# A change to a kernel

A Trainium2 kernel in Tile. Each change is traced through the code before it is run; then its result is given, and at the end why.

## The inputs

From the reference program:

~~~python
D_MODEL = 1024
BATCH = 1
SEQ = 256
DEPTH = 2
CHUNK = 64
Q_BLOCK = 128
RMS_EPS = 1e-6
D_FF = 2816
POOL_WINDOWS = (2, 4, 8, 16)
POOL_GROUP = D_MODEL // 8
POOL_WIDTH = POOL_GROUP * len(POOL_WINDOWS)
FOX_HEADS = 8
FOX_HEAD_DIM = D_MODEL // (2 * FOX_HEADS)
FOX_WIDTH = FOX_HEADS * FOX_HEAD_DIM
AB_IN = POOL_WIDTH + 3 * FOX_WIDTH + FOX_HEADS
AB_MIX = POOL_WIDTH + FOX_WIDTH
MLA_HEADS = 16
MLA_NOPE = 64
MLA_ROPE = 32
MLA_V = 64
MLA_Q_LORA = 256
MLA_KV_LORA = 128
MLA_IN = MLA_Q_LORA + MLA_KV_LORA + MLA_ROPE
ROPE_THETA = 10000.0
N_EVEN = (DEPTH + 1) // 2
N_ODD = DEPTH // 2
N_A_LAYERS = DEPTH // 2
N_B_LAYERS = DEPTH - N_A_LAYERS
EPS = 1e-6
NEG = -1e30
M_HEADS = 8
M_DV = D_MODEL // M_HEADS
M_DQK = M_DV // 2
M_CHUNK = 64
N_QH = 16
N_KVH = 4
HEAD_DIM = 64
CMP_BLOCK = 32
CMP_STRIDE = 16
CMP_HIDDEN = 256
SEL_BLOCK = 64
SEL_TOPK = 16
WINDOW = 512
Q_BLOCK_2 = 64
FORCE_SCORE = 1e4
_drawn_inputs = setup_inputs
def setup_inputs(seed=0):
    out = dict(first_inputs(seed))
    for name, value in second_inputs(seed + 1).items():
        if name != "x":
            out[name + "_2"] = value
    return out
def setup_inputs(seed=0):
    import zlib
    import numpy as np
    out = dict(_drawn_inputs(seed))
    spreads = {}
    factors = {'mla_q_norm': 6.131,
     'mla_kv_norm': 4.02,
     'ffn_norm_2': 3.245,
     'a_g_head_2': 5.45,
     'kv_norm_2': 8.0,
     'cmp_pe_2': 8.0,
     'k_norm_2': 8.0,
     'b_q_norm_2': 8.0}
    for name, (base, spread) in spreads.items():
        noise = np.random.default_rng([zlib.crc32(name.encode()), seed]).standard_normal(out[name].shape)
        drawn = base * np.exp(spread * noise) if base else spread * noise
        out[name] = __import__('jax').numpy.asarray(drawn.astype(out[name].dtype))
    for name, factor in factors.items():
        out[name] = (out[name] * factor).astype(out[name].dtype)
    return out
~~~

## The kernel

This version passes the check below. Parts that the changes do not touch are left out, as marked.

~~~python
from contextlib import ExitStack
import numpy as np
import concourse.bass as bass
import concourse.tile as tile
from concourse import mybir
from concourse._compat import with_exitstack
F32 = mybir.dt.float32
F32R = mybir.dt.float32r
BF = mybir.dt.bfloat16
I32 = mybir.dt.int32
AF = mybir.ActivationFunctionType
ALU = mybir.AluOpType
AX = mybir.AxisListType
PSUM = bass.MemoryType.PSUM
P = 128
# ... lines 16 to 21 left out
EPS = 1e-6
# ... lines 23 to 51 left out
class Unit:
    def __init__(self, hi, lo, k0, n):
        self.hi, self.lo, self.k0, self.n = hi, lo, k0, n
    def at(self, k, a, b):
        o = (k - self.k0) * self.n
        return self.hi[:, o + a:o + b], self.lo[:, o + a:o + b]
class K:
    def __init__(self, tc, ctx):
        self.tc, self.nc, self.ctx = tc, tc.nc, ctx
        e = ctx.enter_context
        self.cst = e(tc.tile_pool(name="cst", bufs=1))
        self.raw = e(tc.tile_pool(name="raw", bufs=NRAW))
        self.spl = e(tc.tile_pool(name="spl", bufs=NSPL))
        self.xt = e(tc.tile_pool(name="xt", bufs=2))
        self.tmp = e(tc.tile_pool(name="tmp", bufs=2))
        self.mm = e(tc.tile_pool(name="mm", bufs=6, space=PSUM))
        self.tr = e(tc.tile_pool(name="tr", bufs=2, space=PSUM))
        self.plan, self.made = [], []
        self.used = self.freed = 0
    def mat(self, w, c0, c1, k0, k1):
        n = c1 - c0
        if (k1 - k0) * n > UNIT:
            for k in range(k0, k1, UNIT // n):
                self.mat(w, c0, c1, k, k + UNIT // n)
            return
        src = w[k0 * P:k1 * P, c0:c1].rearrange("(c p) n -> p c n", p=P)
        self.plan.append(((k1 - k0) * n, k0, n, [(lambda r: r.rearrange("p (c n) -> p c n", n=n), src)], None))
    def pump(self, n=NSPL):
        nc = self.nc
        while len(self.made) < len(self.plan) and len(self.made) < self.freed + n:
            size, k0, n, srcs, cuts = self.plan[len(self.made)]
# ... lines 83 to 91 left out
            self.made.append(Unit(hi, lo, k0, n))
    def take(self):
        self.pump()
        self.used += 1
        return self.made[self.used - 1]
    def free(self, n=None):
        self.freed = self.used if n is None else self.freed + n
        self.pump()
    def mm3(self, out, x, w, start, stop):
        mm = self.nc.tensor.matmul
        (xh, xl), (wh, wl) = x, w
        mm(out, xh, wh, start=start, stop=False)
        mm(out, xh, wl, start=False, stop=False)
        mm(out, xl, wh, start=False, stop=stop)
    def ws3(self, out, w, x, start, stop):
        mm = self.nc.tensor.matmul
        (xh, xl), (wh, wl) = x, w
        mm(out, wh, xh, start=start, stop=False)
        mm(out, wh, xl, start=False, stop=False)
        mm(out, wl, xh, start=False, stop=stop)
    def pair(self):
        return self.xt.tile([P, 8, T], F32R, name="xh"), self.xt.tile([P, 8, T], F32R, name="xl")
    def bank(self):
        return self.mm.tile([P, 512], F32, name="bank")
# ... lines 116 to 124 stand in the diff
        for it in range(3):
            o = y if it < 2 else out
            if n == 1:
                v.tensor_scalar(a, y, y, u, op0=ALU.mult, op1=ALU.mult)
                v.tensor_scalar(o, a, -1.5, y, op0=ALU.add, op1=ALU.mult)
                continue
            v.tensor_mul(a, y, y)
            v.tensor_mul(a, a, u)
            v.tensor_scalar(a, a, -1.5, None, op0=ALU.add)
            v.tensor_mul(o, a, y)
    def split(self, hi, lo, src):
        self.nc.scalar.copy(hi, src)
        self.nc.vector.tensor_sub(lo, src, hi.bitcast(F32))
    def rms(self, rs, src, n, gain=None):
        nc = self.nc
        junk = self.tmp.tile([P, D], BF, name="junk", bufs=1)
        nc.scalar.activation(junk[:, :n], src, AF.Square, accum_out=rs)
        self.rsqrt(rs, rs, 1, 1.0 / n, EPS)
# ... lines 143 to 146 left out
    def turn(self, t, q):
        nc = self.nc
        xh, xl, _, gain, _ = self.nx
        o = slice(t * P, (t + 1) * P)
        c = slice(q * 4, q * 4 + 4)
        with self.first_up():
            ps = self.tbank().rearrange("p (c n) -> p c n", c=4)
            for i in range(4):
                nc.tensor.transpose(ps[:, i, :], self.H[:, t, (q * 4 + i) * P:(q * 4 + i + 1) * P], self.ident)
            xg = self.tmp.tile([P, 4, P], F32, name="xg")
            nc.vector.tensor_mul(xg, ps, gain[:, c].unsqueeze(2).to_broadcast([P, 4, P]))
            self.split(xh[:, c, o], xl[:, c, o], xg)
    def lead(self):
# ... lines 160 to 162 left out
        xh, xl = self.pair()
        rs = self.tmp.tile([P, 2], F32, name="rs")
        self.nx = (xh, xl, rs, *self.gains.pop(0))
    def scales(self, t):
        _, _, rs, _, final = self.nx
        r = rs[:, t:t + 1]
# ... lines 169 to 176 left out
        r1 = pool.tile([P, 2], F32, name="r1", bufs=2)
        self.rms(r1[:, 0:1], h, D)
        junk = self.tmp.tile([P, D], BF, name="junk", bufs=1)
        nc.scalar.activation(junk, g, AF.Square, scale=r1[:, 0:1], accum_out=r1[:, 1:2])
        self.rsqrt(r, r1[:, 1:2], 1, 1.0 / D, EPS)
        nc.vector.tensor_mul(r, r, r1[:, 0:1])
        nc.scalar.mul(h, g, r1[:, 0:1])
    def first(self, us, dots, then=None):
        n = len(us) // 4
        with self.in_order():
            for i, u in enumerate(us):
                dots(u, 0)
                if i in (n - 1, 2 * n - 1):
                    self.turn(1, (i + 1) // n - 1)
            self.scales(1)
            for i, u in enumerate(us):
                dots(u, 1)
                self.free(1)
                if then and i == n:
                    then()
    def tail(self, us, dots, add):
        self.lead()
        with self.in_order():
            for u in us:
                for n in range(2):
                    dots(u, 0, n)
            with self.first_up():
                for n in range(2):
                    add(0, n)
                    if not self.nx:
                        self.store(0, n)
            k = len(us) - 2
            for i, u in enumerate(us[:k]):
                for n in range(2):
                    dots(u, 1, n)
                if i < 2 and self.nx:
                    self.turn(0, i)
            if self.nx:
                self.scales(0)
            for n in range(2):
                for u in us[k:]:
                    dots(u, 1, n)
                with self.first_up():
                    add(1, n)
                if not self.nx:
                    self.store(1, n)
        self.free()
# ... lines 224 to 226 left out
    def rows(self, cols, out=None):
        nc = self.nc
        ps = self.tbank()[:, :T]
        for t in range(2):
            nc.tensor.transpose(ps[:, t * P:(t + 1) * P], cols[:, t:t + 1].to_broadcast([P, P]), self.ident)
        nc.scalar.copy(out, ps[:out.shape[0]])
    def plan_ffn(self, wg, wu, wd, extra={}):
        for j in range(5):
            for w in (wg, wu):
                self.mat(w, j * 512, j * 512 + 512, 0, 8)
            if j in extra:
                extra[j]()
        for q in range(4):
            srcs = [(lambda r, z=z: r.rearrange("p (c z n) -> p c z n", z=2, n=256)[:, :, z, :],
                     w[q * 256:(q + 1) * 256, 2560:].rearrange("(c p) n -> p c n", p=P))
                    for z, w in enumerate((wg, wu))]
            self.plan.append((UNIT, q * 2, 512, srcs, None))
        self.mat(wd, 0, D, 0, 22)
    def ffn(self, hooks=None):
        nc = self.nc
        xh, xl, rs = self.nx[:3]
        tk = [slice(0, P), slice(P, T)]
        with ExitStack() as ctx:
            hp = ctx.enter_context(self.tc.tile_pool(name="hT", bufs=1))
# ... lines 251 to 253 left out
            def flush():
                for _ in range(len(late)):
                    late.pop(0)()
            def act(j, t, g, u, w):
                s = self.tmp.tile([P, 512], F32, name="sil")
                nc.scalar.activation(s[:, :w], g, AF.Silu, scale=rs[:, t:t + 1])
                nc.vector.scalar_tensor_tensor(s[:, :w], u, rs[:, t:t + 1], s[:, :w], op0=ALU.mult, op1=ALU.mult)
                def turn():
                    n = w // P
                    pt = self.tbank().rearrange("p (c n) -> p c n", c=4)
                    for c in range(n):
                        nc.tensor.transpose(pt[:, c, :], s[:, c * P:(c + 1) * P], self.ident)
                    self.split(hh[:, j * 4:j * 4 + n, tk[t]], hl[:, j * 4:j * 4 + n, tk[t]], pt[:, :n, :])
                late.append(turn)
            def dots(ps, us, t):
                for u in us:
                    for k in range(u.k0, u.k0 + 2):
                        self.mm3(ps, (xh[:, k, tk[t]], xl[:, k, tk[t]]), u.at(k, 0, 512), k == 0, k == 7)
            us = [self.take() for _ in range(4)]
            ps = [[self.bank(), self.bank()] for _ in range(2)]
            self.first(us, lambda u, t: dots(ps[0][t], [u], t))
            for _ in range(4):
                u = self.take()
                for t in range(2):
                    dots(ps[1][t], [u], t)
                self.free()
# ... lines 280 to 283 left out
            for j in range(1, 6):
                pair = []
                for _ in range(2 if j < 5 else 1):
                    ps = [self.bank(), self.bank()]
                    pair.append(ps)
                    for q in range(4):
                        u = self.take()
                        for t in range(2):
                            dots(ps[t], [u], t)
                        flush()
                        self.free()
# ... lines 295 to 301 left out
            ys = [[self.bank(), self.bank()] for _ in range(2)]
            def down(u, t, n):
                k = u.k0
                self.mm3(ys[t][n], (hh[:, k, tk[t]], hl[:, k, tk[t]]), u.at(k, n * 512, n * 512 + 512), k == 0, k == 21)
            def add(t, n):
                h = self.H[:, t, n * 512:(n + 1) * 512]
                nc.vector.scalar_tensor_tensor(h, ys[t][n], 0.5, h, op0=ALU.mult, op1=ALU.add)
            for i in range(17):
                u = self.take()
                for t in range(2):
                    for n in range(2):
                        down(u, t, n)
                if i % 4 == 1:
                    flush()
                self.free()
# ... lines 317 to 344 stand in the diff
        nc.vector.scalar_tensor_tensor(out, x, 0.0, a, op0=ALU.min, op1=ALU.subtract)
    def three(self, pool, src, sign):
        nc = self.nc
        out = pool.tile([P, T], BF, name="three")
        nc.vector.memset(out, 0.0)
        r = self.tmp.tile([P, 512], F32, name="sil")[:8].rearrange("p (a t) -> p a t", a=2)
        b = pool.tile([8, T], BF, name="threeb")
        nc.vector.tensor_scalar(r[:, 0], src, sign, None, op0=ALU.mult)
        nc.vector.tensor_copy(out[0:8], r[:, 0])
        nc.vector.tensor_sub(r[:, 1], r[:, 0], out[0:8])
# ... lines 355 to 358 left out
    def cumsum_rows(self, lf):
        nc = self.nc
        ps = self.tbank()
        tri2 = self.c[:, C_TRI:C_TRI + T]
        nc.tensor.matmul(ps[:8, :T], lf[:, 0, :], tri2, start=True, stop=False, skip_group_check=True)
        nc.tensor.matmul(ps[:8, P:T], lf[:, 1, :], tri2[:, :P], start=False, stop=True, skip_group_check=True)
        return ps[:8, :T]
    def attention(self, pool, heads, q, k, v, yh, yl, y0, mask, extra=None, scale=None, fill=None):
# ... lines 367 to 370 left out
        def logits(p):
            p0 = self.bank()[:, :T].rearrange("p (j s) -> p j s", j=2)
            p1 = self.bank().rearrange("p (j s) -> p j s", j=2)
# ... lines 374 to 381 left out
            m2 = mask.unsqueeze(1).to_broadcast([P, 2, P])
# ... lines 383 to 385 left out
        def soft(p):
            p0, p1 = S[p]
            st = pool.tile([P, 3, 4], F32, name="st", bufs=3)
            nc.vector.tensor_reduce(st[:, 0, 0:2], p0, axis=AX.X, op=ALU.max, negate=True)
            nc.vector.tensor_reduce(st[:, 0, 2:4], p1, axis=AX.X, op=ALU.max, negate=True)
            if scale is not None:
                for t in range(2):
                    nc.vector.tensor_scalar(st[:, 0, 2 * t:2 * t + 2], st[:, 0, 2 * t:2 * t + 2], scale[:, t:t + 1], None,
                                            op0=ALU.mult)
            sc = [1.0, 1.0] if scale is None else [scale[:, 0:1], scale[:, 1:2]]
            e0 = pool.tile([P, 2, P], F32, name="e0", bufs=2)
            e1 = pool.tile([P, 2, T], F32, name="e1", bufs=2)
            for j in range(2):
                nc.scalar.activation(e0[:, j], p0[:, j], AF.Exp, bias=st[:, 0, j:j + 1], scale=sc[0],
                                     accum_out=st[:, 1, j:j + 1])
                nc.scalar.activation(e1[:, j], p1[:, j], AF.Exp, bias=st[:, 0, 2 + j:3 + j], scale=sc[1],
                                     accum_out=st[:, 1, 2 + j:3 + j])
            nc.vector.reciprocal(st[:, 2], st[:, 1])
            nc.gpsimd.tensor_mul(e0, e0, st[:, 2, 0:2].unsqueeze(2).to_broadcast([P, 2, P]))
            nc.gpsimd.tensor_mul(e1, e1, st[:, 2, 2:4].unsqueeze(2).to_broadcast([P, 2, T]))
            S[p] = [e0, e1]
        def turn(p):
            e0, e1 = S[p]
            S[p] = []
            for j in range(2):
                pt = self.tbank()[:, :384]
                nc.tensor.transpose(pt[:, 0:P], e0[:, j], self.ident)
                nc.tensor.transpose(pt[:, P:T], e1[:, j, :P], self.ident)
                nc.tensor.transpose(pt[:, T:384], e1[:, j, P:], self.ident)
                et = pool.tile([P, 384], F32, name="et", bufs=3)
                (nc.vector.tensor_copy if j else nc.scalar.copy)(et, pt)
                S[p].append(et)
        def values(p):
            po = self.bank()[:, :T]
# ... lines 420 to 425 left out
            self.split(yh[:, y0 + p, :], yl[:, y0 + p, :], po)
        for s in range(pairs + 2):
# ... lines 428 to 435 left out
            if 0 <= s - 1 < pairs:
                turn(s - 1)
    def plan_fox(self, w, wp, wo):
        self.mat(w, 1536, 2056, 0, 8)
        for c in (512, 1024, 0):
            self.mat(w, c, c + 512, 0, 8)
# ... lines 442 to 444 left out
    def cols3(self, xh, xl, n, us=None, c0=0, free=True):
        us = us or [self.take() for _ in range(4)]
        for c in range(c0, c0 + n):
            ps = self.bank()[:, :T]
            for u in us:
                for k in range(u.k0, u.k0 + 2):
                    self.ws3(ps, u.at(k, c * P, c * P + P), (xh[:, k, :], xl[:, k, :]), k == 0, k == 7)
            yield c, ps
        if free:
            self.free()
    def fox(self, bias):
        nc = self.nc
        xh, xl, rs = self.nx[:3]
        with ExitStack() as ctx:
            pool = ctx.enter_context(self.tc.tile_pool(name="fox", bufs=1))
            v = pool.tile([P, 2, 512], F32, name="v")
            lf = pool.tile([P, 2, 8], F32, name="lf")
            pv = [[self.bank(), self.bank()] for _ in range(2)]
            def dots(u, t):
                k = u.k0
                for n in range(2):
# ... lines 466 to 475 stand in the diff
            qT = pool.tile([P, 4, T], F32, name="qT")
            kz = pool.tile([P, 8, T], F32, name="kz")
            nc.gpsimd.memset(kz, 0.0)
            for c, ps in self.cols3(xh, xl, 4):
                if c == 0:
                    self.rows(rs, rb)
                nc.vector.scalar_tensor_tensor(qT[:, c, :], ps, 0.125, rb, op0=ALU.mult, op1=ALU.mult)
            f3 = None
            for c, ps in self.cols3(xh, xl, 4):
                if c == 1:
                    f3 = self.three(pool, self.cumsum_rows(lf), -1.0)
# ... lines 487 to 489 left out
            yh, yl = self.pair()
# ... lines 491 to 495 left out
            nc.vector.reciprocal(inv, self.c[:, C_CNT:C_CNT + 16])
            us = [self.take() for _ in range(4)]
            def pool_in(g0):
                for g, ps in self.cols3(xh, xl, 2, us, g0, g0 == 2):
# ... lines 500 to 507 left out
                    df = self.tmp.tile([P, 512], F32, name="sil")[:, :T]
                    nc.vector.scalar_tensor_tensor(df, s[:, 16:], 1.0 / w, u[:, 16:], op0=ALU.mult, op1=ALU.subtract)
                    nc.vector.tensor_mul(df[:, :w], s[:, 16:16 + w], inv[:, :w])
                    nc.vector.tensor_sub(df[:, :w], df[:, :w], u[:, 16:16 + w])
                    self.split(yh[:, g, :], yl[:, g, :], df)
            def pooled():
                wp = self.take()
                for g in range(4):
                    ps = self.bank()[:, :T]
                    self.ws3(ps, wp.at(g, 0, P), (yh[:, g, :], yl[:, g, :]), True, True)
                    y = self.tmp.tile([P, 512], F32, name="sil")[:, :T]
                    nc.scalar.mul(y, ps, self.g[:, G_PS + g:G_PS + g + 1])
                    self.split(yh[:, g, :], yl[:, g, :], y)
                self.free()
            self.attention(
                pool, 8, lambda h, t: qT[:, h // 2, t * P:(t + 1) * P], lambda h: kz[:, h, :],
                lambda h, s: v[:, s, h * 64:h * 64 + 64], yh, yl, 4, self.mcb,
                extra=lambda h: (self.sel[:, h, :], f3), fill={0: lambda: pool_in(0), 1: lambda: pool_in(2), 3: pooled})
            self.mix_out(yh, yl)
    def plan_mla(self, w, wq, wkv, wo):
        self.mat(w, 0, 416, 0, 8)
# ... lines 529 to 540 left out
    def rope_tables(self, positions):
# ... lines 542 to 545 left out
        with self.tc.tile_pool(name="rope", bufs=1) as pool:
            pi = pool.tile([P, T], I32, name="pi")
            nc.sync.dma_start(pi, positions.to_broadcast([P, T]))
# ... lines 549 to 551 left out
            v.tensor_scalar(ang, ang, self.c[:, C_FRQ:C_FRQ + 1], None, op0=ALU.mult)
            v.tensor_scalar(n, ang, 1.0 / (2 * np.pi), 12582912.0, op0=ALU.mult, op1=ALU.add)
            v.tensor_scalar(n, n, -12582912.0, None, op0=ALU.add)
# ... lines 555 to 558 left out
            for c in (c1, c2, c3):
                v.scalar_tensor_tensor(ang, n, -c, ang, op0=ALU.mult, op1=ALU.add)
# ... lines 561 to 563 left out
            v.tensor_scalar(self.sin, self.sin, self.c[:, C_SGN:C_SGN + 1], None, op0=ALU.mult)
            v.tensor_scalar(ang, ang, float(np.pi / 2), None, op0=ALU.add)
            v.tensor_scalar(n, ang, float(np.pi), None, op0=ALU.is_gt)
            v.scalar_tensor_tensor(ang, n, -two_pi, ang, op0=ALU.mult, op1=ALU.add)
            v.tensor_scalar(ang, ang, lim, -lim, op0=ALU.min, op1=ALU.max)
            nc.scalar.activation(self.cos, ang, AF.Sin)
    def rope(self, out, ps, n):
        nc = self.nc
        sw = self.tmp.tile([P, 512], F32, name="sil")[:, :T]
# ... lines 573 to 576 left out
    def mla(self):
        nc = self.nc
        xh, xl, rs = self.nx[:3]
        with ExitStack() as ctx:
# ... lines 581 to 595 left out
            def latent_kv(t):
# ... lines 597 to 601 left out
                def turn():
                    pt = self.tbank()[:, :P]
                    nc.tensor.transpose(ptr[:32, o], cn[:, t, 384:], self.ident)
                    nc.tensor.transpose(pt, cn[:, t, 256:384], self.ident)
                    nc.scalar.mul(ch[:, 2, o], pt, gc[:, 2:3])
                    nc.vector.scalar_tensor_tensor(cl[:, 2, o], pt, gc[:, 2:3], ch[:, 2, o].bitcast(F32), op0=ALU.mult,
                                                   op1=ALU.subtract)
                return turn
            def latent_q(t):
                o = slice(t * P, (t + 1) * P)
                nc.vector.tensor_copy(cn[:, t, :256], pq[t])
                def turn():
                    pt = self.tbank()[:, :T].rearrange("p (c n) -> p c n", c=2)
                    for c in range(2):
                        nc.tensor.transpose(pt[:, c, :], cn[:, t, c * P:(c + 1) * P], self.ident)
                    for c in range(2):
                        nc.scalar.mul(ch[:, c, o], pt[:, c], gc[:, c:c + 1])
                        nc.vector.scalar_tensor_tensor(cl[:, c, o], pt[:, c], gc[:, c:c + 1], ch[:, c, o].bitcast(F32),
                                                       op0=ALU.mult, op1=ALU.subtract)
                return turn
            def proj(u, t, kv):
                ps, o, n = (pk[t], 256, 416) if kv else (pq[t], 0, 256)
                for k in range(u.k0, u.k0 + 2):
                    self.mm3(ps, (xh[:, k, t * P:(t + 1) * P], xl[:, k, t * P:(t + 1) * P]), u.at(k, o, n), k == 0, k == 7)
            us = [self.take() for _ in range(4)]
            with self.in_order():
                for u in us:
                    proj(u, 0, True)
                    if u.k0 == 2:
                        self.turn(1, 0)
                turns = [latent_kv(0)]
                proj(us[0], 0, False)
                self.turn(1, 1)
                self.scales(1)
                for u in us[1:3]:
                    proj(u, 0, False)
                with self.first_up():
                    for u in us:
                        proj(u, 1, True)
                    turns.append(latent_kv(1))
                proj(us[3], 0, False)
                with self.first_up():
                    turns.append(latent_q(0))
                for i, u in enumerate(us):
# ... lines 646 to 657 left out
            def queries(i):
                us = [self.take(), self.take()]
                def dots(a):
                    ps = self.bank()[:, :T]
                    for z, u in enumerate(us):
                        self.ws3(ps, u.at(z, a, a + P), (ch[:, z, :], cl[:, z, :]), z == 0, z == 1)
                    return ps
                for c in range(2):
                    ps = dots(512 + c * P)
                    qr = self.tmp.tile([P, 512], F32, name="sil")[:, :T]
# ... lines 668 to 671 left out
                    for z in range(2):
                        ps = dots((2 * c + z) * P)
# ... lines 674 to 676 left out
                self.free()
            def keys(i, then=None):
                u = self.take()
                nc.scalar.copy(kT[64:96, 8 * i:8 * i + 4, :], kr.unsqueeze(1).to_broadcast([32, 4, T]))
                nc.vector.tensor_copy(kT[64:96, 8 * i + 4:8 * i + 8, :], kr.unsqueeze(1).to_broadcast([32, 4, T]))
                for c in range(4):
                    ps = self.bank()[:, :T]
# ... lines 684 to 687 left out
                    if then and c == 1:
                        then()
                for t in range(2):
                    ps = self.bank()
# ... lines 692 to 694 left out
                self.free()
# ... lines 696 to 699 left out
            queries(0)
            for t in range(2):
                r = rq[:, t:t + 1]
                norm(r, cn[:, t, :256], t, 256)
                nc.vector.tensor_scalar(r, r, 96 ** -0.5, None, op0=ALU.mult)
            yh, yl = self.pair()
            self.attention(
                pool, 16, lambda h, t: qT[:, h, t * P:(t + 1) * P], lambda h: kT[:, h, :],
                lambda h, s: v[:, s, h * 64:h * 64 + 64], yh, yl, 0, self.mmb, scale=rq,
                fill={0: lambda: keys(1), 1: lambda: queries(1)})
            self.mix_out(yh, yl)
# ... lines 711 to 717 stand in the diff
            self.mm3(ps, (xh[:, k, t * P:(t + 1) * P], xl[:, k, t * P:(t + 1) * P]), u.at(k, n0, n1), k == 0, k == 7)
    def tok3(self, xh, xl, ps, us, n0, n1):
        for t in range(2):
            for u in us:
                self.dots2(xh, xl, ps[t], u, t, n0, n1)
    def mlstm(self, bias):
        nc = self.nc
        mm = nc.tensor.matmul
        xh, xl, rs = self.nx[:3]
        with ExitStack() as ctx:
            pool = ctx.enter_context(self.tc.tile_pool(name="mlstm", bufs=1))
            rb = pool.tile([P, T], F32, name="rb")
# ... lines 730 to 743 stand in the diff
                pf = self.tbank()
                mm(pf[:, 0:8], tri, lf[:, 0, :], start=True, stop=True, skip_group_check=True)
                mm(pf[:, 8:16], one, lf[:, 0, :], start=True, stop=False, skip_group_check=True)
                mm(pf[:, 8:16], tri, lf[:, 1, :], start=False, stop=True, skip_group_check=True)
                F = pool.tile([P, 2, 8], F32, name="F")
                nc.vector.tensor_copy(F.rearrange("p a b -> p (a b)"), pf[:, :16])
                a = pool.tile([P, 2, 8], F32, name="a")
                nc.vector.tensor_sub(a, li, F)
                pa = self.tbank()
                for t in range(2):
                    nc.tensor.transpose(pa[:8, t * P:(t + 1) * P], a[:, t, :], self.ident)
# ... lines 755 to 762 left out
                em = pool.tile([P, 2, 8], F32, name="em")
                emf = em.rearrange("p a b -> p (a b)")
                nc.vector.tensor_add(emf, pm[:, :16], F.rearrange("p a b -> p (a b)"))
                nc.scalar.activation(emf, emf, AF.Exp, scale=-1.0)
                return a, m3, em
# ... lines 768 to 770 left out
            for c, ps in self.cols3(xh, xl, 4):
                if c == 0:
                    self.rows(rs, rb)
                if c == 2:
                    a, m3, em = decay()
                for j in range(2):
                    o = slice(64 * j, 64 * j + 64)
                    nc.vector.scalar_tensor_tensor(qz[o, 2 * c + j, :], ps[o], 0.125, rb[o], op0=ALU.mult, op1=ALU.mult)
            for c, ps in self.cols3(xh, xl, 4):
# ... lines 780 to 782 left out
            for n in range(2):
                ps = [self.bank(), self.bank()]
                for _ in range(4):
                    u = self.take()
                    self.tok3(xh, xl, ps, [u], 0, 512)
                    self.free()
                for t in range(2):
                    nc.scalar.mul(v1[:, t, n * 4:n * 4 + 4, :128], ps[t].rearrange("p (h d) -> p h d", h=4), rs[:, t:t + 1])
            y = pool.tile([P, 2, D], F32, name="y")
            yh, yl = self.pair()
            mt2 = self.mtb.unsqueeze(1).to_broadcast([P, 2, P])
            S = {}
            def weigh(h):
                pe = self.bank()[:, :384]
                mm(pe[:, :T], self.sel[:, h, :], m3, start=True, stop=False, skip_group_check=True)
                mm(pe[:, T:], self.sel[:, h, :], m3[:, P:], start=False, stop=False, skip_group_check=True)
                for o in (0, T):
                    mm(pe[:, o:o + P], self.identb, self.mtb, start=False, stop=True, skip_group_check=True)
                pq = self.bank()[:, :384]
                c = h // 2
                mm(pq[:, :T], kT[:, c, :P], qz[:, h, :], start=True, stop=True, skip_group_check=True)
                mm(pq[:, T:], kT[:, c, P:], qz[:, h, P:], start=True, stop=True, skip_group_check=True)
                w = pool.tile([P, 384], F32, name="w", bufs=3)
                nc.scalar.activation(w[:, :T], pe[:, :T], AF.Exp, bias=a[:, 0, h:h + 1])
                nc.scalar.activation(w[:, T:], pe[:, T:], AF.Exp, bias=a[:, 1, h:h + 1])
                nc.vector.tensor_mul(w, w, pq)
                S[h] = w
            def apply(h, pn, i):
                w = S.pop(h)
                o = slice(i * 129, i * 129 + 129)
# ... lines 813 to 835 stand in the diff
                for t in range(2):
                    o = slice(t * P, (t + 1) * P)
                    ps = self.tbank().rearrange("p (c n) -> p c n", c=4)[:, :n]
                    for i in range(n):
                        nc.tensor.transpose(ps[:, i, :], y[:, t, (h0 + i) * P:(h0 + i + 1) * P], self.ident)
# ... lines 841 to 869 stand in the diff
    def kv(self, ctx, w2):
        nc = self.nc
        per = self.ctx.enter_context(self.tc.tile_pool(name="per", bufs=1))
        self.kT = per.tile([P, 2, 2, T], F32, name="kTs")
        self.vv = per.tile([P, 2, 2, T], F32, name="vvs")
        self.kc = per.tile([P, 4, 32], F32, name="kcs")
        self.vc = per.tile([P, 4, 64], F32, name="vcs")
        self.kq = per.tile([P, 3], F32, name="kq")
        nc.vector.tensor_scalar(self.kq, self.g[:, G_KN:G_KN + 3], self.g[:, G_QN:G_QN + 1], 0.125, op0=ALU.mult, op1=ALU.mult)
        nc.gpsimd.memset(self.kc, 0.0)
        cp = self.cp = ctx.enter_context(self.tc.tile_pool(name="cmp", bufs=1))
# ... lines 881 to 884 left out
        xh, xl, rs = self.nx[:3]
        with ExitStack() as inner:
            pool = inner.enter_context(self.tc.tile_pool(name="kv", bufs=1))
            kns = []
            def branch(b, ps):
                for t in range(2):
                    nc.scalar.mul(self.vv[:, t, b, :], ps[t][:, T:], rs[:, t:t + 1])
                    kn = pool.tile([P, 4, 64], F32, name="kn", bufs=4)
                    self.head_norm(kn, ps[t][:, :T].rearrange("p (h d) -> p h d", d=64), rs[:, t:t + 1], 4)
                    kns.append((b, t, kn))
            def turn():
                b, t, kn = kns.pop(0)
                pt = self.tbank()[:, :T].rearrange("p (c n) -> p c n", c=2)
                for c in range(2):
                    nc.tensor.transpose(pt[:, c, :], kn[:, 2 * c:2 * c + 2, :].rearrange("p h d -> p (h d)"), self.ident)
                nc.vector.tensor_scalar(self.kT[:, :, b, t * P:(t + 1) * P], pt, self.kq[:, 1 + b:2 + b], None, op0=ALU.mult)
            ps = [self.bank(), self.bank()]
            self.first([self.take() for _ in range(4)], lambda u, t: self.dots2(xh, xl, ps[t], u, t, 0, 512))
            branch(0, ps)
            ps = [self.bank(), self.bank()]
            for _ in range(4):
                u = self.take()
                self.tok3(xh, xl, ps, [u], 0, 512)
                self.free()
            branch(1, ps)
            self.lead()
            for q in range(2):
                self.turn(0, q)
            self.scales(0)
            rb = pool.tile([P, T], F32, name="rb")
            self.rows(rs, rb)
            for c, ps in self.cols3(xh, xl, 4):
# ... lines 917 to 921 left out
                if c > 0:
                    turn()
            turn()
    def plan_cmp(self, w1):
        self.mat(w1, 0, 256, 0, 16)
    def cmp_build(self, b):
# ... lines 928 to 932 left out
        for i in range(2):
            src = self.tk[:, b, :, 16 * i:16 * i + 240].rearrange("p h (c j s) -> p j h c s", j=8, s=2)[..., 0]
            pe = self.pe[:, b * 16 + 8 * i:b * 16 + 8 * i + 8]
            ex = self.tmp.tile([P, 512], F32, name="sil").rearrange("p (j h c) -> p j h c", h=4, c=16)[:, :, :, :15]
            nc.vector.tensor_add(ex, src, pe.unsqueeze(2).unsqueeze(3).to_broadcast([P, 8, 4, 15]))
            self.split(*[e[:, 8 * i:8 * i + 8, :, :15] for e in self.ex], ex)
    def cmp_prod(self, b, late):
        nc = self.nc
        ps = self.bank()[:, :T]
        for q in range(4):
            u = self.take()
            for j in range(q * 4, q * 4 + 4):
                self.mm3(ps, [e[:, j].rearrange("p h c -> p (h c)") for e in self.ex], u.at(j, 0, T), j == 0, j == 15)
            self.free()
# ... lines 947 to 949 left out
    def cmp_turn(self, b, hid, late):
# ... lines 951 to 954 left out
        if b == 0:
# ... lines 956 to 961 left out
            self.head_norm(kn, pk.unsqueeze(1), None, 1)
            def keys():
# ... lines 964 to 966 left out
                nc.vector.tensor_scalar(self.kc[:64, :, :15], kv4, self.kq[:64, 0:1], None, op0=ALU.mult)
                nc.vector.tensor_scalar(self.kc[64:, :, 16:31], kv4, self.kq[:64, 0:1], None, op0=ALU.mult)
            late.append(keys)
            return
        hr = self.tk.rearrange("p a h n -> p (a h n)")[:, :1024].rearrange("p (c h n) -> p c h n", c=2, h=4)
        for c in range(2):
            nc.vector.tensor_copy(
                hr[:, c].rearrange("p h (g s) -> p h g s", g=4),
# ... lines 975 to 983 left out
    def head_norm(self, out, ps, rs, n):
        nc = self.nc
        sq = self.tmp.tile([P, 4, P], F32, name="xg").rearrange("p a b -> p (a b)")[:, :n * 64]
        sq = sq.rearrange("p (h d) -> p h d", d=64)
        r = self.tmp.tile([P, n], F32, name=f"hrr{n}")
        nc.scalar.activation(sq, ps, AF.Square, scale=1.0 if rs is None else rs)
        nc.vector.tensor_reduce(r, sq, axis=AX.X, op=ALU.add)
# ... lines 991 to 998 left out
    def nsa(self):
        nc = self.nc
        mm = nc.tensor.matmul
        xh, xl, rs = self.nx[:3]
        with ExitStack() as ctx:
# ... lines 1004 to 1019 left out
            def evac(parts, t, h0):
                raw = self.tmp.tile([P, 512], F32, name="sil")
                sq = self.tmp.tile([P, 4, P], F32, name="xg").rearrange("p a b -> p (a b)")
# ... lines 1023 to 1030 left out
            def turn(raw, t, c0):
                pt = self.tbank().rearrange("p (c n) -> p c n", c=4)
                for c in range(4):
                    nc.tensor.transpose(pt[:, c, :], raw[:, c * P:(c + 1) * P], self.ident)
                nc.vector.tensor_copy(qT[:, c0:c0 + 4, t * P:(t + 1) * P], pt)
# ... lines 1036 to 1085 left out
            yh, yl = self.pair()
# ... lines 1087 to 1099 left out
            def soft(p):
                st = pool.tile([P, 3, 3, 4], F32, name="st", bufs=2)
                es = []
                for i, x in enumerate(S[p]):
# ... lines 1104 to 1114 left out
                    for b in range(m):
                        h = 2 * p + (b // 2 if i == 0 else i - 1)
                        nc.scalar.activation(e[:, b], x3[:, b], AF.Exp, bias=st[:, 0, i, b:b + 1],
                                             scale=rq[:, min(i, 1), h:h + 1],
# ... lines 1119 to 1127 left out
            def turn(p):
                e0, *e1 = S[p]
                S[p] = []
                for j in range(2):
                    et = pool.tile([P, 2, 384], F32, name="et", bufs=3)
                    for b in range(2):
                        pt = self.tbank()[:, :384]
                        nc.tensor.transpose(pt[:, :P], e0[:, 2 * j + b], self.ident)
                        nc.tensor.transpose(pt[:, P:T], e1[j][:, b, :P], self.ident)
                        nc.tensor.transpose(pt[:, T:], e1[j][:, b, P:], self.ident)
                        (nc.scalar.copy if b else nc.vector.tensor_copy)(et[:, b], pt)
                    S[p].append(et)
# ... lines 1140 to 1181 left out
    ps = k.tbank()[:, :8]
# ... lines 1183 to 1306 left out
~~~

## The check

Each version is built for the chip and then run in the instruction-level simulator with its race detector on. The run must end, and the outputs must be finite and agree with the reference within bounds. A version can fail by a data race, a semaphore race, a deadlock, NaN or inf, wrong values, a read of memory that it has not written, or a refusal by the build. The simulator fills memory that was never written with NaN and refuses most reads of bytes that still belong to an earlier tile. Tile gives a tile its slot at its first write; tiles of one tag take their slots in the order in which the code first writes them, while other ready work may be reordered; a deadlock over slots is found when the kernel is built. The race detector takes semaphore waits and drains, with what follows from them, as order. Queue order serves between TensorE's matmuls and transposes, except in the row-tile case below; on another engine it does not order a compute instruction's write after an earlier compute instruction's read, whatever the distance. It also counts as data races, when nothing orders them, two engines on one PSUM bank and 32-partition quadrant, reads included; two matmuls from different row tiles of one tiling mode into one bank and quadrant; and two Pool instructions in which different Q7 cores both read or both write the same 16 partitions, the cores being counted from each operand's start partition. A wait on an engine's compute instruction covers its earlier compute instructions. Most reads of SBUF or PSUM bytes last written under another tensor's name are refused, padding included.

## Change 1, to the kernel above

~~~diff
--- before.py
+++ after.py
@@ -116,9 +116,8 @@
     def tbank(self):
         return self.tr.tile([P, 512], F32, name="tbank")
     def rsqrt(self, out, x, n, scale=1.0, eps=0.0):
-        u = self.tmp.tile([P, n], F32, name=f"rsu{n}")
-        a = self.tmp.tile([P, n], F32, name=f"rsa{n}")
-        y = self.tmp.tile([P, n], F32, name=f"rsy{n}")
+        shape = [P, *n] if isinstance(n, tuple) else [P, n]
+        u, a, y = (self.tmp.tile(shape, F32, name=f"rs{c}{'x'.join(map(str, shape[1:]))}") for c in "uay")
         v = self.nc.gpsimd
         v.tensor_scalar(u, x, 0.5 * scale, 0.5 * eps, op0=ALU.mult, op1=ALU.add)
         v.tensor_scalar(y.bitcast(I32), u.bitcast(I32), -0.5, float(0x5ef759df - 2 ** 31), op0=ALU.mult, op1=ALU.add)
@@ -317,28 +316,31 @@
             self.tail([self.take() for _ in range(5)], down, add)
     def plan_out(self, w):
         self.mat(w, 0, D, 0, 8)
-    def mix_out(self, yh, yl, then=None):
+    def mix_out(self, yh, yl, then={}):
         nc = self.nc
         ys = [[self.bank(), self.bank()] for _ in range(2)]
         def dots(u, t, n):
             k = u.k0
             self.mm3(ys[t][n], (yh[:, k, t * P:(t + 1) * P], yl[:, k, t * P:(t + 1) * P]),
                      u.at(k, n * 512, n * 512 + 512), k == 0, k == 7)
-        for k in range(4):
+        m = max(4, *then) if then else 4
+        for k in range(m):
+            if k in then:
+                then[k]()
             u = self.take()
             for t in range(2):
                 for n in range(2):
                     dots(u, t, n)
             self.free()
-        if then:
-            then()
+        if m in then:
+            then[m]()
         def add(t, n):
             h = self.H[:, t, n * 512:(n + 1) * 512]
             nc.vector.tensor_add(h, ys[t][n], h)
-        self.tail([self.take() for _ in range(4)], dots, add)
-    def log_sigmoid(self, out, x, n):
-        nc = self.nc
-        a = self.tmp.tile([P, n], F32, name=f"lsa{n}")
+        self.tail([self.take() for _ in range(8 - m)], dots, add)
+    def log_sigmoid(self, out, x):
+        nc = self.nc
+        a = self.tmp.tile([P, 2, 8], F32, name="lsa")
         nc.vector.scalar_tensor_tensor(a, x, -1.0, x, op0=ALU.mult, op1=ALU.min)
         nc.scalar.activation(a, a, AF.Exp)
         nc.scalar.activation(a, a, AF.Ln, bias=1.0)
@@ -466,10 +468,11 @@
                     self.mm3(pv[t][n][:, :260], (xh[:, k, t * P:(t + 1) * P], xl[:, k, t * P:(t + 1) * P]),
                              u.at(k, n * 260, n * 260 + 260), k == 0, k == 7)
             self.first([self.take() for _ in range(8)], dots)
+            f = pool.tile([P, 2, 8], F32, name="f")
             for t in range(2):
-                f = pool.tile([P, 8], F32, name="f", bufs=2)
-                nc.vector.scalar_tensor_tensor(f, pv[t][1][:, 252:260], rs[:, t:t + 1], bias, op0=ALU.mult, op1=ALU.add)
-                self.log_sigmoid(lf[:, t, :], f, 8)
+                nc.vector.scalar_tensor_tensor(f[:, t, :], pv[t][1][:, 252:260], rs[:, t:t + 1], bias, op0=ALU.mult, op1=ALU.add)
+            self.log_sigmoid(lf, f)
+            for t in range(2):
                 nc.scalar.mul(v[:, t, :260], pv[t][0][:, :260], rs[:, t:t + 1])
                 nc.scalar.mul(v[:, t, 260:], pv[t][1][:, :252], rs[:, t:t + 1])
             rb = pool.tile([P, T], F32, name="rb")
@@ -711,7 +714,9 @@
     def plan_mlstm(self, w, wo):
         for c in (2048, 0, 512, 1024, 1536):
             self.mat(w, c, c + 512, 0, 8)
-        self.mat(w, 2560, 3088, 0, 8)
+        for c in (2560, 2824):
+            for k in (0, 3, 6):
+                self.mat(w, c, c + 264, k, min(k + 3, 8))
         self.plan_out(wo)
     def dots2(self, xh, xl, ps, u, t, n0, n1):
         for k in range(u.k0, min(u.k0 + UNIT // u.n, 8)):
@@ -730,14 +735,20 @@
             sg = pool.tile([P, 2, D], F32, name="sg")
             lf = pool.tile([P, 2, 8], F32, name="lf")
             li = pool.tile([P, 2, 8], F32, name="li")
+            hs = pool.tile([P, 2], F32, name="hs")
+            f = pool.tile([P, 2, 16], F32, name="f")
+            def gate(t, c, ps):
+                o = sg[:, t, c:c + ps.shape[-1]]
+                nc.scalar.activation(o, ps, AF.Tanh, scale=hs[:, t:t + 1])
+                nc.gpsimd.tensor_scalar(o, o, 0.5, 0.5, op0=ALU.mult, op1=ALU.add)
             ps = [self.bank(), self.bank()]
             self.first([self.take() for _ in range(4)], lambda u, t: self.dots2(xh, xl, ps[t], u, t, 0, 512))
+            nc.gpsimd.tensor_scalar(hs, rs, 0.5, None, op0=ALU.mult)
             for t in range(2):
-                f = pool.tile([P, 16], F32, name="f", bufs=2)
-                nc.vector.scalar_tensor_tensor(f, ps[t][:, :16], rs[:, t:t + 1], bias, op0=ALU.mult, op1=ALU.add)
-                nc.vector.tensor_copy(li[:, t, :], f[:, :8])
-                self.log_sigmoid(lf[:, t, :], f[:, 8:], 8)
-                nc.scalar.activation(sg[:, t, :496], ps[t][:, 16:], AF.Sigmoid, scale=rs[:, t:t + 1])
+                nc.vector.scalar_tensor_tensor(f[:, t, :], ps[t][:, :16], rs[:, t:t + 1], bias, op0=ALU.mult, op1=ALU.add)
+                gate(t, 0, ps[t][:, 16:])
+            nc.vector.tensor_copy(li, f[:, :, :8])
+            self.log_sigmoid(lf, f[:, :, 8:])
             def decay():
                 tri = self.c[:, C_TRI:C_TRI + P]
                 one = self.c[:, C_ONE:C_ONE + P]
@@ -813,23 +824,25 @@
                 mm(pn[0][:, o], w[:, :P], v1[:, 0, h, :], start=True, stop=True, skip_group_check=True)
                 mm(pn[1][:, o], w[:, P:T], v1[:, 0, h, :], start=True, stop=False, skip_group_check=True)
                 mm(pn[1][:, o], w[:, T:], v1[:, 1, h, :], start=False, stop=True, skip_group_check=True)
-            def finish(t, pn, h0, n):
-                num = pn.rearrange("p (h d) -> p h d", d=129)[:, :n, :128]
-                den = pn.rearrange("p (h d) -> p h d", d=129)[:, :n, 128]
-                r = pool.tile([P, 4, 3], F32, name="hr", bufs=2)
-                nc.vector.scalar_tensor_tensor(r[:, 0, :n], den, -1.0, em[:, t, h0:h0 + n], op0=ALU.mult, op1=ALU.max)
-                nc.vector.tensor_tensor(r[:, 0, :n], den, r[:, 0, :n], op=ALU.max)
-                nc.vector.reciprocal(r[:, 1, :n], r[:, 0, :n])
-                sq = pool.tile([P, 3, P], F32, name="sq", bufs=2)
-                nc.scalar.activation(sq[:, :n], num, AF.Square)
-                nc.vector.tensor_reduce(r[:, 2, :n], sq[:, :n], axis=AX.X, op=ALU.add)
-                nc.vector.tensor_mul(r[:, 3, :n], r[:, 1, :n], r[:, 1, :n])
-                nc.vector.tensor_mul(r[:, 2, :n], r[:, 2, :n], r[:, 3, :n])
-                self.rsqrt(r[:, 2, :n], r[:, 2, :n], n, 1.0 / P, EPS)
-                nc.vector.tensor_mul(r[:, 1, :n], r[:, 1, :n], r[:, 2, :n])
-                yv = y[:, t, h0 * P:(h0 + n) * P].rearrange("p (h d) -> p h d", d=P)
-                nc.vector.tensor_mul(yv, num, r[:, 1, :n].unsqueeze(2).to_broadcast([P, n, P]))
-                nc.gpsimd.tensor_mul(yv, yv, sg[:, t, h0 * P:(h0 + n) * P].rearrange("p (h d) -> p h d", d=P))
+            def finish(pn, h0, n):
+                r = pool.tile([P, 4, 2, 3], F32, name="hr", bufs=2)[:, :, :, :n]
+                num = [x.rearrange("p (h d) -> p h d", d=129)[:, :n, :128] for x in pn]
+                for t in range(2):
+                    den = pn[t].rearrange("p (h d) -> p h d", d=129)[:, :n, 128]
+                    nc.vector.scalar_tensor_tensor(r[:, 0, t], den, -1.0, em[:, t, h0:h0 + n], op0=ALU.mult, op1=ALU.max)
+                    nc.vector.tensor_tensor(r[:, 0, t], den, r[:, 0, t], op=ALU.max)
+                    sq = pool.tile([P, 3, P], F32, name="sq", bufs=2)
+                    nc.scalar.activation(sq[:, :n], num[t], AF.Square)
+                    nc.vector.tensor_reduce(r[:, 2, t], sq[:, :n], axis=AX.X, op=ALU.add)
+                nc.vector.reciprocal(r[:, 1], r[:, 0])
+                nc.gpsimd.tensor_mul(r[:, 3], r[:, 1], r[:, 1])
+                nc.gpsimd.tensor_mul(r[:, 2], r[:, 2], r[:, 3])
+                self.rsqrt(r[:, 2], r[:, 2], (2, n), 1.0 / P, EPS)
+                nc.gpsimd.tensor_mul(r[:, 1], r[:, 1], r[:, 2])
+                for t in range(2):
+                    yv = y[:, t, h0 * P:(h0 + n) * P].rearrange("p (h d) -> p h d", d=P)
+                    nc.vector.tensor_mul(yv, num[t], r[:, 1, t].unsqueeze(2).to_broadcast([P, n, P]))
+                    nc.gpsimd.tensor_mul(yv, yv, sg[:, t, h0 * P:(h0 + n) * P].rearrange("p (h d) -> p h d", d=P))
             gh = self.g[:, G_HEAD:G_HEAD + 8]
             def turn(h0, n):
                 c = slice(h0, h0 + n)
@@ -841,29 +854,28 @@
                     xg = self.tmp.tile([P, 4, P], F32, name="xg")[:, :n]
                     nc.vector.tensor_mul(xg, ps, gh[:, c].unsqueeze(2).to_broadcast([P, n, P]))
                     self.split(yh[:, c, o], yl[:, c, o], xg)
+            groups = ((0, 3), (3, 3), (6, 2))
             weigh(0)
             weigh(1)
-            ps = [[self.bank()[:, :264], self.bank()[:, :264]] for _ in range(2)]
-            for _ in range(8):
-                u = self.take()
-                for n in range(2):
-                    self.tok3(xh, xl, ps[n], [u], n * 264, n * 264 + 264)
-                self.free()
-            for n in range(2):
-                for t in range(2):
-                    nc.scalar.activation(sg[:, t, 496 + n * 264:760 + n * 264], ps[n][t], AF.Sigmoid, scale=rs[:, t:t + 1])
-            groups = ((0, 3), (3, 3), (6, 2))
-            for g, (h0, n) in enumerate(groups):
-                pn = [self.bank()[:, :387] for _ in range(2)]
-                for i in range(n):
-                    if h0 + i + 2 < 8:
-                        weigh(h0 + i + 2)
-                    apply(h0 + i, pn, i)
-                for t in range(2):
-                    finish(t, pn[t], h0, n)
-                if g > 0:
-                    turn(*groups[g - 1])
-            self.mix_out(yh, yl, lambda: turn(*groups[2]))
+            for h in range(8):
+                if h in (0, 3):
+                    ps = [self.bank()[:, :264] for _ in range(2)]
+                if h < 6:
+                    self.tok3(xh, xl, ps, [self.take()], 0, 264)
+                    self.free()
+                    weigh(h + 2)
+                if h in (2, 5):
+                    for t in range(2):
+                        gate(t, 496 if h == 2 else 760, ps[t])
+                g = h // 3
+                h0, n = groups[g]
+                if h == h0:
+                    pn = [self.bank()[:, :387] for _ in range(2)]
+                apply(h, pn, h - h0)
+                if h == h0 + n - 1:
+                    finish(pn, h0, n)
+            turn(*groups[0])
+            self.mix_out(yh, yl, {3: lambda: turn(*groups[1]), 6: lambda: turn(*groups[2])})
     def plan_kv(self, w):
         for c in (512, 1024, 0):
             self.mat(w, c, c + 512, 0, 8)
~~~

### Trace

1. The hunks, in order.
- `rsqrt`: tuple `n` allowed; `tmp` tags become `rsu3`-style or `rsu2x3`.
- `mix_out`: `then` becomes a dict; the number of units before `tail` becomes `m`, and `tail` gets `8 - m` units. `log_sigmoid`: tile `lsa` becomes [P,2,8].
- `fox`: one `f` [P,2,8] and one `log_sigmoid` for both token tiles.
- `plan_mlstm`: the last 528 columns are planned as six units of 264 columns.
- `mlstm` head: new tiles `hs` and `f`; `gate` uses Tanh and a Pool affine.
- `finish`: both token tiles at once; `hr` is [P,4,2,3].
- `mlstm` main loop: dots, weights, gates and `apply` interleaved per head; `mix_out` gets turns keyed 3 and 6.

2. `rsqrt`. For `n` = 3 in the old style the names are as before, since `shape[1:]` has one entry. For `(2, 3)` the tiles are [P,2,3] under `rsu2x3`, and for `(2, 2)` under `rsu2x2`. `n == 1` is false for a tuple, so the three-instruction branch with `v.tensor_mul` runs on [P,2,n] operands, which matches `r[:, 2]`. All are SBUF operands, legal on Pool. This closes.

3. `fox` gates. Does `log_sigmoid(lf, f)` read an unwritten part of `f`? The loop writes `f[:, 0, :]` and `f[:, 1, :]`, all 16 columns, first. `a` is written whole by `scalar_tensor_tensor`, and `out` is `lf`, whole. The later `cumsum_rows(lf)` reads the same tile. Closes.

4. `plan_mlstm` units. `ffn` walks two k per 512-column unit and `mix_out` one k per 1024-column unit, so `UNIT` is 1024. A 264-column unit of three k is 792 elements, below `UNIT`, so `mat` does not split it. `UNIT // 264` is 3, so `dots2` runs k = 0..2, 3..5, then `min(9, 8)` gives 6..7. Start is at k == 0, stop at k == 7. Six units are planned; the loop takes one for each `h < 6`. Units 0..2 fill `ps` for columns 2560, units 3..5 for 2824. Closes.

5. `gate` columns. First call: width 496 at 0. At h = 2: 264 at 496, ending at 760. At h = 5: 264 at 760, ending at 1024. `sg` is covered. Is tanh equal to the former sigmoid? `hs` is half `rs`, and 0.5·tanh(x/2)+0.5 is the sigmoid. `finish` for group 0 reads `sg[:, t, 0:384]`, for group 1 384..767, for group 2 768..1023; the call at h = 5 precedes the `finish` at h = 5. Pool touches only SBUF there, as the Trainium skill's PSUM page demands. Closes.

6. PSUM slots of tag `bank`, six of them. At h = 0 the live ones are `ps` (2), `pe` and `pq` of one weigh (2), `pn` (2): six. At h = 3 new `ps` can take the slots that the gate readers release, and the new `pn` at worst waits on `finish` of group 0, whose instructions are Vector, Scalar and Pool ones needing no further bank. No cycle is seen. The `w` tag has three buffers; before `apply(h)` the live ones are h, h+1, h+2. Closes.

7. `finish`. `r[:, 0, t]`, `r[:, 2, t]` are written for t = 0, 1 before `reciprocal(r[:, 1], r[:, 0])` and the Pool products. The view `[:, :, :, :n]` with n = 2 touches only written columns. Each Vector instruction takes one PSUM input at most: `den` with `em`, `den` with `r`, `num[t]` with `r`. Closes.

8. `mix_out` with `then = {3: ..., 6: ...}`. `m = max(4, 3, 6)` = 6. Trips k = 0..5 take six units; at k = 3 group 1 is turned, giving `yh[:, 3:6]` before unit 3 reads `yh[:, 3]`. After the loop `then[6]()` writes `yh[:, 6:8]` before `tail`. Group 0 was turned before `mix_out`. So the mixing operands are written in time. For `fox` and `mla` an empty dict gives `m` = 4 and the old split.

9. `tail` now gets `8 - 6` = 2 units. Does its body suit that? First it calls `self.lead()`, which makes a fresh pair `xh, xl` and sets `self.nx`. The dots for t = 0 run over both units, then `add(0, n)`. Then `k = len(us) - 2` is 0, and `for i, u in enumerate(us[:k])` runs zero trips. That loop holds `if i < 2 and self.nx: self.turn(0, i)`. With four units k was 2, and the calls `turn(0, 0)` and `turn(0, 1)` were made. With two units neither is made. `self.scales(0)` follows without them, and the dots for t = 1 go through `us[0:]` in full, so the matmuls themselves are complete.

10. Who else writes the token-0 half of the new pair? `turn(t, q)` writes `xh[:, c, o]` with `o = slice(t * P, (t + 1) * P)`. The printed starting stages (`first`, and the `mla` projection) call only `self.turn(1, ...)`. `kv` calls `self.turn(0, q)`, but after its own `self.lead()`, so on a later pair. Thus columns 0..127 of all eight chunks of the pair made in the `mlstm` tail get no writer.

11. Who reads them? The stage after `mlstm` is left out of the print by name, but every printed stage starts from `self.nx[:3]`, and `mlstm` is followed by others (`kv` and `nsa`), so `self.nx` is set. With four units, as in `kv`, `first` runs `dots(u, 0)` for `us[0]` before any `turn(1, ...)`. That `mm3` reads `xh[:, k, 0:128]` and `xl`, k = 0 and 1. At that point the new tile has no write at all, and even after both `turn(1, ...)` calls only columns 128..255 are written. The bytes are the slot's earlier pair (two buffers) or never written.

12. Weighing. The loss of the two `turn(0, i)` calls is certain on every schedule: it is a trip count of zero. The first consequence is TensorE reading bytes that no instruction wrote under that tile's name, which the simulator refuses before a wrong value can reach an output. A builder that objects to a read before a tile's first write would turn this into a refusal at build; no printed line shows such a check. Everything else traced closes. The forecast is a failure by a read of unwritten or foreign bytes in the stage after `mlstm`.

Verdict before the run: it reads memory that it has not written, or goes out of bounds (chance of passing: 4 in 100).

### Result

The version read memory that it had not written, or went out of bounds.

~~~text
RuntimeError: Attempt to read data for sbuf tensor xh_11966 (id: 2346) accessed memory that's potentially conflicting with
  - xh_9416 (line 113, id: 1525)
~~~

## Trying a fix

Steps 9 to 11 found the fault. `xh_11966` (id 2346) is the tensor being read, likely the pair from `mlstm`'s `tail`, whose token-0 half gets no `turn(0, q)`. Its bytes still belong to `xh_9416` (id 1525), to which the message's line 113 in `pair` belongs.

~~~diff
--- before.py
+++ after.py
@@ -212,4 +212,6 @@
                     self.turn(0, i)
             if self.nx:
+                for q in range(k, 2):
+                    self.turn(0, q)
                 self.scales(0)
             for n in range(2):
~~~

With two units `k` is 0, so both token-0 turns now run, after `add(0, n)` and before `scales(0)`. With four or five units the new range is empty, so other tails stay as they were. The turns add no tile beyond those of the usual tail, and the four `ys` banks are untouched. What remains is a second fault in the interleaved `mlstm` loop or in `finish`, which the first could have hidden; the traced counts there close. Chance of passing: 88 in 100.

The patched version passed the check.

The run confirms that the added turns close the refusal and that no second fault was reported; the patched version was not run on a chip. The patch cures the fault and keeps all of the change. It does not restore the interleaving of the four-unit tail: with two units both turns stand together before all of the token-1 dots. With one unit `k` would be -1 and `turn(0, -1)` wrong; `first` likewise makes no turn below four units. No printed call reaches either.

## Why change 1 failed

The deciding rule is the check's: most reads of bytes that still belong to an earlier tile are refused, and a new pair from `self.lead()` holds nothing until the `turn` calls write it. Before the change `mix_out` always gave `tail` four units, so `us[:k]` ran the two trips that carried both turns. A chip would multiply leftover bytes as token-0 activations (not run).

The trace in hindsight. The cause and the outcome were both reached. Step 9 decided it, and steps 10 and 11 found no other writer and an early reader. One count is false: step 2 speaks of a "three-instruction branch", but the printed branch has four instructions, three `v.tensor_mul` and one `v.tensor_scalar`; its conclusion does not rest on the count. Step 11 offered "the slot's earlier pair (two buffers) or never written"; the message settles the former. Its reader rested on the left-out order of stages, and the message leaves the reading instruction unnamed. The bank and `w` counts of step 6, loosely argued for h = 3, stand in code that the repair does not touch, and the patched version passed, so no slot deadlock or race was reported there.

To carry over. When a change alters the length of a list handed to a helper, run the helper's loops at the new length and look for work, such as `self.turn(0, i)`, that rides on the trip count rather than on the list's own items.
